# A change to a kernel

A Trainium2 kernel in Tile. Each change is traced through the code before it is run; then its result is given, and at the end why.

## The inputs

From the reference program:

~~~python
D_MODEL = 1024
BATCH = 1
SEQ = 2048
DEPTH = 2
DEC_BATCH = 1
DEC_SEQ = 32
PAST_LEN = 2048
CHUNK = 64
N_MIXERS = 2
N_LAYERS_A = (DEPTH + 1) // 2
N_LAYERS_B = DEPTH // 2
EPS = 1e-6
NEG_INF = -1e30
A_HEADS = 16
A_HEAD_DIM = D_MODEL // A_HEADS
A_BAND_CHUNKS = 8
A_WINDOW = A_BAND_CHUNKS * CHUNK
REL_CLIP = 128
B_HEADS = 16
B_NOPE = 64
B_ROPE = 32
B_VDIM = 64
KV_LORA = 256
Q_LORA = 384
B_IN = Q_LORA + KV_LORA + B_ROPE + B_HEADS * B_VDIM
ROPE_THETA = 10000.0
Q_BLOCK = 128
kernel_name = "hybrid_streaming_band_mla_step"
_drawn_inputs = setup_inputs
def setup_inputs(seed: int = 0) -> dict:
    key = jax.random.key(seed)
    ks = jax.random.split(key, 32)
    f32 = jnp.float32
    def nrm(k, shape, s):
        return jax.random.normal(k, shape, f32) * s
    def gain(k, shape):
        return 1.0 + 0.02 * jax.random.normal(k, shape, f32)
    a_cache = min(A_WINDOW, PAST_LEN)
    D = D_MODEL
    return {
        "x_prompt": nrm(ks[0], (BATCH, SEQ, D), 1.0),
        "x_sample": nrm(ks[1], (DEC_BATCH, DEC_SEQ, D), 1.0),
        "cache_a_k": nrm(ks[2], (N_LAYERS_A, DEC_BATCH, a_cache, A_HEADS, A_HEAD_DIM), 1.0),
        "cache_a_v": nrm(ks[3], (N_LAYERS_A, DEC_BATCH, a_cache, A_HEADS, A_HEAD_DIM), 1.0),
        "cache_mla_ckv": nrm(ks[4], (N_LAYERS_B, DEC_BATCH, PAST_LEN, KV_LORA), 1.0),
        "cache_mla_krope": nrm(ks[5], (N_LAYERS_B, DEC_BATCH, PAST_LEN, B_ROPE), 1.0),
        "c_prompt": nrm(ks[6], (BATCH, D), 1.0),
        "c_sample": nrm(ks[7], (DEC_BATCH, D), 1.0),
        "norm_g": gain(ks[8], (DEPTH, D)),
        "ada_w": nrm(ks[9], (DEPTH, D, 3 * D), 0.5 * D ** -0.5),
        "ada_b": nrm(ks[10], (DEPTH, 3 * D), 0.02),
        "a_w_in": nrm(ks[11], (N_LAYERS_A, D, 4 * D), D ** -0.5),
        "a_g_q": gain(ks[12], (N_LAYERS_A, A_HEAD_DIM)),
        "a_g_k": gain(ks[13], (N_LAYERS_A, A_HEAD_DIM)),
        "a_rel_bias": nrm(ks[14], (N_LAYERS_A, A_HEADS, 2 * REL_CLIP + 1), 0.5),
        "a_w_out": nrm(ks[15], (N_LAYERS_A, D, D), D ** -0.5),
        "b_w_in": nrm(ks[16], (N_LAYERS_B, D, B_IN), D ** -0.5),
        "b_g_cq": gain(ks[17], (N_LAYERS_B, Q_LORA)),
        "b_w_uq": nrm(ks[18], (N_LAYERS_B, Q_LORA, B_HEADS * (B_NOPE + B_ROPE)), Q_LORA ** -0.5),
        "b_g_ckv": gain(ks[19], (N_LAYERS_B, KV_LORA)),
        "b_w_ukv": nrm(ks[20], (N_LAYERS_B, KV_LORA, B_HEADS * (B_NOPE + B_VDIM)), KV_LORA ** -0.5),
        "b_g_qn": gain(ks[21], (N_LAYERS_B, B_NOPE)),
        "b_g_qr": gain(ks[22], (N_LAYERS_B, B_ROPE)),
        "b_g_kn": gain(ks[23], (N_LAYERS_B, B_NOPE)),
        "b_g_kr": gain(ks[24], (N_LAYERS_B, B_ROPE)),
        "b_w_out": nrm(ks[25], (N_LAYERS_B, B_HEADS * B_VDIM, D), (B_HEADS * B_VDIM) ** -0.5),
    }
def setup_inputs(seed=0):
    import zlib
    import numpy as np
    out = dict(_drawn_inputs(seed))
    spreads = {}
    factors = {'cache_a_k': 5.51,
     'cache_a_v': 4.396,
     'cache_mla_ckv': 8.0,
     'cache_mla_krope': 8.0,
     'norm_g': 2.888,
     'a_g_q': 8.0,
     'a_g_k': 2.762,
     'a_rel_bias': 8.0,
     'b_g_cq': 8.0,
     'b_w_uq': 3.88,
     'b_g_ckv': 2.862,
     'b_g_qn': 8.0,
     'b_g_qr': 8.0,
     'b_g_kn': 8.0}
    for name, (base, spread) in spreads.items():
        noise = np.random.default_rng([zlib.crc32(name.encode()), seed]).standard_normal(out[name].shape)
        drawn = base * np.exp(spread * noise) if base else spread * noise
        out[name] = __import__('jax').numpy.asarray(drawn.astype(out[name].dtype))
    for name, factor in factors.items():
        out[name] = (out[name] * factor).astype(out[name].dtype)
    return out
~~~

## The kernel

This version passes the check below. Parts that the changes do not touch are left out, as marked.

~~~python
from contextlib import ExitStack
import concourse.bass as bass
import concourse.tile as tile
from concourse import mybir
from concourse.masks import make_identity
from concourse._compat import with_exitstack
F32 = mybir.dt.float32
F32R = mybir.dt.float32r
AF = mybir.ActivationFunctionType
ALU = mybir.AluOpType
AX = mybir.AxisListType
PSUM = bass.MemoryType.PSUM
DRAM = bass.MemoryType.DRAM
D = 1024
SEQ = 2048
NS = 32
KT = D // 128
EPS = 1e-6
NEG = -1e30
AH = 16
NBLK = SEQ // 512
ASCALE = 64 ** -0.5
BSCALE = 96 ** -0.5
EXT = 1024
def f32(ap):
    return ap if ap.dtype == F32 else ap.bitcast(F32)
def f32r(ap):
    return ap.bitcast(F32R)
def flip(t, c0, c1):
    n = t.shape[1]
    a = t[:, n - c1:n - c0]
    return bass.AP(a.tensor, a.offset + c1 - c0 - 1, [list(a.ap[0]), [-1, c1 - c0]])
@with_exitstack
def trunk(ctx: ExitStack, tc: tile.TileContext, I, O, stop=99):
    nc = tc.nc
    V, S, G, T = nc.vector, nc.scalar, nc.gpsimd, nc.tensor
    def dma(dst, src, eng=nc.sync):
        eng.dma_start(f32(dst), f32(src))
    const = ctx.enter_context(tc.tile_pool(name="const", bufs=1))
# ... lines 40 to 53 stand in the diff
    ones = const.tile([128, 64], F32, name="ones")
    V.memset(ones, 1.0)
    half_ones = const.tile([128, 2, 128], F32R, name="half_ones")
    V.memset(f32(half_ones), 0.0)
    V.tensor_copy(half_ones[:, 0, 0:64], ones[:, 0:64])
    V.tensor_copy(half_ones[:, 1, 64:128], ones[:, 0:64])
    def slot():
        return wp.tile([128, 2, 512], F32R, tag="w", name="w")
    def split(hi, lo, src, hi_eng=S):
        if hi_eng is S:
            S.copy(hi, src)
        else:
            hi_eng.tensor_copy(hi, src)
        G.tensor_tensor(lo, src, f32(hi), ALU.subtract)
    def wpair(srcs, alloc=None, stage=None):
        raw = f32((stage or slot)())
        out = []
        for i, src in enumerate(srcs):
            n = src.shape[-1] if len(src.shape) == 2 else src.shape[1] * src.shape[2]
            dst = raw[:, i, 0:n]
            dma(dst if len(src.shape) == 2 else dst.rearrange("p (a b) -> p a b", b=src.shape[2]), src)
            w = (alloc or slot)()
            split(w[:, 0, 0:n], w[:, 1, 0:n], dst)
            out.append(w)
        return out
    def rstd(ssq, n, inv, rows=128):
        ms = small.tile([128, 16], F32, tag="ms", name="ms")[:rows, :n]
        if isinstance(inv, float):
            V.tensor_scalar(ms, ssq, inv, EPS, ALU.mult, ALU.add)
        else:
            V.tensor_tensor(ms, ssq, inv, ALU.mult)
            V.tensor_scalar(ms, ms, EPS, None, ALU.add)
        y = small.tile([128, 16], F32, tag="rs", name="rs")[:rows, :n]
        t = small.tile([128, 16], F32, tag="rt", name="rt")[:rows, :n]
        S.activation(t, ms, AF.Ln)
        S.activation(y, t, AF.Exp, scale=-0.5)
        V.tensor_tensor(t, y, y, ALU.mult)
        V.scalar_tensor_tensor(t, t, -0.5, ms, ALU.mult, ALU.mult)
        V.scalar_tensor_tensor(y, t, 1.5, y, ALU.add, ALU.mult)
        return y
    def mm3(out, lhs, rhs, start, stop):
        T.matmul(out, lhs[0], rhs[0], start=start, stop=False)
        T.matmul(out, lhs[0], rhs[1], start=False, stop=False)
        T.matmul(out, lhs[1], rhs[0], start=False, stop=stop)
    def bank(tag):
        return psum["pool"].tile([128, 512], F32, tag=tag, name=tag, bufs=psum["bufs"][tag])
    cT = const.tile([128, KT, 2], F32, name="cT")
    dma(cT[:, :, 0], I["c_prompt"].rearrange("o (k p) -> p (o k)", p=128))
    dma(cT[:, :, 1], I["c_sample"].rearrange("o (k p) -> p (o k)", p=128))
    e = small.tile([128, 16], F32, tag="ms", name="e")
    cf = cT.rearrange("p k c -> p (k c)")
    S.activation(e, cf, AF.Exp, scale=-1.0)
    V.tensor_scalar(e, e, 1.0, None, ALU.add)
# ... lines 107 to 110 left out
    def ada(i):
        gn = const.tile([128, KT], F32, name=f"gn{i}")
        dma(gn, I["norm_g"][i].rearrange("(k p) -> p k", p=128))
        gc = const.tile([128, KT, 2], F32, name=f"gc{i}")
        sc = const.tile([128, KT, 2], F32, name=f"sc{i}")
        tmp = f32(slot())
        adab, modr = tmp[0:2, 0, :], tmp[0:2, 1, :]
        for pair in range(3):
            acc = [bank("mm") for _ in range(2)]
            for k in range(KT):
                w = f32(slot()).rearrange("p a b -> p (a b)")
                dma(w, I["ada_w"][i, 128 * k:128 * k + 128, 1024 * pair:1024 * pair + 1024])
                for n in range(2):
                    T.matmul(acc[n][0:2, :], cT[:, k, :], w[:, 512 * n:512 * n + 512],
                             start=(k == 0), stop=(k == KT - 1))
            for n in range(2):
                c0 = 1024 * pair + 512 * n
                dma(adab, bass.AP(I["ada_b"].tensor, I["ada_b"].offset + i * 3 * D + c0,
                                           [[0, 2], [1, 512]]))
                V.tensor_tensor(modr, acc[n][0:2, :], adab, ALU.add)
# ... lines 131 to 134 left out
                for q in range(4):
                    T.transpose(tp[:, 2 * q:2 * q + 2], modr[:, 128 * q:128 * q + 128], ident[0:2, 0:2])
                src = tp[:, 0:8].rearrange("p (k c) -> p k c", c=2)
                ks = slice(4 * n, 4 * n + 4)
                if pair == 0:
                    V.tensor_copy(sc[:, ks, :], src)
                else:
                    V.scalar_tensor_tensor(gc[:, ks, :], src, 1.0,
                                           gn[:, ks].unsqueeze(2).broadcast_to([128, 4, 2]),
                                           ALU.add, ALU.mult)
        gcol.append(gc)
        scol.append(sc)
    def xnorm(x, rows=128):
        sq = small.tile([128, 2], F32, tag="sq", name="sq")
        for n in range(2):
            junk = bank("tp")
            S.activation(junk[:rows, :], x[:, 512 * n:512 * n + 512], AF.Square, accum_out=sq[:rows, n:n + 1])
        s1 = small.tile([128, 1], F32, tag="s1", name="s1")
# ... lines 153 to 161 stand in the diff
            S.activation(h, tp, AF.Identity, bias=scol[layer][:, k, 0:1], scale=gcol[layer][:, k, 0:1])
            split(dst[k][:, 0, :], dst[k][:, 1, :], h, V)
    def to_hsT(xs, layer, dst):
        tp = bank("tp")
        for k in range(KT):
            T.transpose(tp[:, 32 * k:32 * k + 32], xs[:, 128 * k:128 * k + 128], ident[0:32, 0:32])
        h = small.tile([128, KT, 32], F32, tag="hs32", name="hs32", bufs=1)
        src = tp[:, 0:256].rearrange("p (k t) -> p k t", t=32)
        V.tensor_tensor(h, src, gcol[layer][:, :, 1:2].broadcast_to([128, KT, 32]), ALU.mult)
        V.tensor_tensor(h, h, scol[layer][:, :, 1:2].broadcast_to([128, KT, 32]), ALU.add)
        split(dst[:, :, 0:32], dst[:, :, 32:64], h, V)
    ada(0)
    actx = ExitStack()
    at = actx.enter_context(tc.tile_pool(name="at", bufs=2))
    def at1(shape, name, dt=F32, bufs=1):
        return at.tile(shape, dt, tag=name, name=name, bufs=bufs)
    rext_d = dram.tile([AH, EXT], F32, name="rext")
    ext_d = dram.tile([AH, EXT], F32, name="ext")
    rb = wp.tile([128, 2, 512], F32R, tag="w", name="rb")
    rbf = f32(rb).rearrange("p a b -> p (a b)")[0:AH, :]
    rr = wp.tile([128, 2, 512], F32R, tag="w", name="rr")
    rrf = f32(rr).rearrange("p a b -> p (a b)")[0:AH, :]
    V.memset(rbf, 0.0)
    dma(rbf[:, 0:257], I["a_rel_bias"][0])
    V.tensor_copy(rbf[:, 257:EXT], rbf[:, 256:257].broadcast_to([AH, EXT - 257]))
    rev = bass.AP(rbf.tensor, rbf.offset + EXT - 1, [list(rbf.ap[0]), [-1, EXT]])
    V.tensor_copy(rrf, rev)
    dma(ext_d, rbf)
    dma(rext_d, rrf)
    gq = const.tile([128, 1], F32, name="gq")
    gk = const.tile([128, 1], F32, name="gk")
    gkr = const.tile([128, 2, 64], F32, name="gkr")
    for h in range(2):
        dma(gq[64 * h:64 * h + 64, :], I["a_g_q"][0].rearrange("(p o) -> p o", o=1))
        dma(gk[64 * h:64 * h + 64, :], I["a_g_k"][0].rearrange("(p o) -> p o", o=1))
        dma(gkr[:, h, :], bass.AP(I["a_g_k"].tensor, I["a_g_k"].offset, [[0, 128], [1, 64]]))
    V.tensor_scalar(gq, gq, ASCALE, None, ALU.mult)
    zs_d = dram.tile([4, NS, D], F32, name="zs")
    oz_d = dram.tile([8, 128, SEQ], F32, name="oz")
    ca_d = dram.tile([8, 2, 128, 512], F32R, name="carry_k")
    cv_d = dram.tile([8, 128, 1024], F32R, name="carry_v")
    xs = f32(slot()).rearrange("p a b -> p (a b)")[0:NS, :]
    hsT = at1([128, KT, 64], "hsT", F32R)
    dma(xs, I["x_sample"][0])
    xnorm(xs, NS)
    to_hsT(xs, 0, hsT)
    KA = [[at1([128, 512], f"KA{h}{b}", F32R) for b in range(2)] for h in range(2)]
    KG = [[at1([65, 512], f"KG{h}{b}", F32R) for b in range(2)] for h in range(2)]
    for h in range(2):
        for b in range(2):
            V.tensor_scalar(KG[h][b][64:65, :].rearrange("o (a c) -> o a c", c=64),
                            ones[64:65, :].unsqueeze(1).broadcast_to([1, 8, 64]), -1.0, None, ALU.mult)
# ... lines 214 to 357 stand in the diff
        for b in range(2):
            blk = 2 * half + b
            xn = []
            for j in range(4):
                x = f32(slot()).rearrange("p a b -> p (a b)")
                dma(x, xsrc[512 * blk + 128 * j:512 * blk + 128 * j + 128, :])
# ... lines 364 to 370 stand in the diff
            for k in range(0, KT, 2):
                W += wpair([I["a_w_in"][0, 128 * i:128 * i + 128, :].rearrange("p (s c) -> p s c", s=4)
# ... lines 373 to 387 stand in the diff
                for k in range(KT):
                    for n in range(2):
                        T.matmul(p[0:64, :], hsT[:, k, :], W[k][:, n, :],
                                 start=(k == 0 and n == 0), stop=(k == KT - 1 and n == 1))
                zt = at1([NS, 512], "o")
                S.copy(zt, p[32:64, :])
                V.tensor_tensor(zt, p[0:32, :], zt, ALU.add)
                dma(zs_d[:, :, 128 * g:128 * g + 128].rearrange("s t c -> t s c"),
                             zt.rearrange("t (s c) -> t s c", s=4))
                vt = None
            else:
                vt = at1([128, 4, 256], "VT", F32R, 3)
# ... lines 400 to 408 stand in the diff
    if stop <= 1:
        dma(O["dbg"].rearrange("(a b) c -> a b c", a=8), oz_d)
        pctx.close()
        wctx.close()
        return
    sctx = ExitStack()
    sp = sctx.enter_context(tc.tile_pool(name="sp", bufs=1))
    def row(n=NS):
        return f32(slot()).rearrange("p a b -> p (a b)")[0:n, :]
    def sums(src, n, d, rows=NS):
        q = sp.tile([NS, 1024], F32, tag="sqs", name="sqs")[:rows, 0:n * d]
        S.activation(q, src, AF.Square)
        s = small.tile([NS, 16], F32, tag="sss", name="sss")[:rows, 0:n]
        V.tensor_reduce(s, q.rearrange("p (h d) -> p h d", d=d), AX.X, ALU.add)
        return s
    def block_diag(dst, qT, gcl):
        V.memset(f32(dst), 0.0)
        for p2 in range(2):
            for e in range(2):
                rs = slice(64 * e, 64 * e + 64)
                cs = slice(64 * p2 + 32 * e, 64 * p2 + 32 * e + 32)
                src = qT[rs, 0:256].rearrange("p (q r t) -> p q r t", r=2, t=32)[:, :, p2, :]
                hi, lo = dst[rs, :, p2, 0, cs], dst[rs, :, p2, 1, cs]
                S.activation(hi, src, AF.Copy, scale=gcl[rs, 0:1])
                V.scalar_tensor_tensor(lo, src, gcl[rs, 0:1], f32(hi), ALU.mult, ALU.subtract)
# ... lines 434 to 439 left out
    def transposed_p(P, n_keys, PT):
        nt = (n_keys + 127) // 128
        for i0 in range(0, nt, 4):
            b = bank("tp")
            n = min(4, nt - i0)
            for i in range(n):
                c0 = 128 * (i0 + i)
                kk = min(128, n_keys - c0)
                T.transpose(b[0:kk, 128 * i:128 * i + 128], P[:, c0:c0 + kk], ident)
            kk = 128 if n > 1 else min(128, n_keys - 128 * i0)
            assert (n_keys - 128 * i0) >= 128 * n or n == 1
            cs = slice(128 * i0, 128 * (i0 + n))
            S.copy(PT[0:kk, 0, cs], b[0:kk, 0:128 * n])
            V.tensor_tensor(PT[0:kk, 1, cs], b[0:kk, 0:128 * n], f32(PT[0:kk, 0, cs]), ALU.subtract)
    def softmax_rows(sc, n):
        m = small.tile([128, 1], F32, tag="smx", name="smx")
        V.tensor_reduce(m, sc, AX.X, ALU.max)
        V.tensor_scalar(m, m, -1.0, None, ALU.mult)
        l = small.tile([128, 1], F32, tag="sml", name="sml")
        S.activation(sc, sc, AF.Exp, bias=m, accum_out=l)
        V.reciprocal(l, l)
        return l
    def diag_out(o, r, dst, quad):
        for i in range(4):
            c0 = 256 * quad + 64 * i
            S.activation(dst[:, c0:c0 + 64], o[32 * i:32 * i + 32, 64 * i:64 * i + 64], AF.Copy,
                         scale=r[32 * i:32 * i + 32, 0:1])
    def gated_T(o, z, dst):
        e = row()
        S.activation(e, z, AF.Exp, scale=-1.0)
        V.tensor_scalar(e, e, 1.0, None, ALU.add)
# ... lines 471 to 473 left out
        rows_T(o, KT, dst)
    def rows_T(x, nk, dst):
        tp = bank("tp")
        for k in range(nk):
            T.transpose(tp[:, 32 * k:32 * k + 32], x[:, 128 * k:128 * k + 128], ident[0:32, 0:32])
        src = tp[:, 0:32 * nk].rearrange("p (k t) -> p k t", t=32)
        S.copy(dst[:, :, 0:32], src)
        V.tensor_tensor(dst[:, :, 32:64], src, f32(dst[:, :, 0:32]), ALU.subtract)
    def s_proj(lhsT, nk, rhs, n, dst):
        p = bank("mm")
# ... lines 484 to 487 left out
        S.copy(dst, p[32:64, 0:n])
        V.tensor_tensor(dst, p[0:32, 0:n], dst, ALU.add)
# ... lines 490 to 492 left out
    dma(O["av_s"], sv_)
    gkrow = gkr[0:NS, 0:1, :].broadcast_to([NS, 16, 64])
    for t in (sq_, sk_):
        r = rstd(sums(t, 16, 64), 16, 1.0 / 64, NS)
        V.tensor_tensor(t.rearrange("p (h d) -> p h d", d=64), t.rearrange("p (h d) -> p h d", d=64),
                        r.unsqueeze(2).broadcast_to([NS, 16, 64]), ALU.mult)
    BD = sp.tile([128, 4, 2, 2, 128], F32R, name="BD")
    tp = bank("tp")
    for p2 in range(8):
        T.transpose(tp[:, 32 * p2:32 * p2 + 32], sq_[:, 128 * p2:128 * p2 + 128], ident[0:32, 0:32])
    block_diag(BD, tp, gq)
    V.tensor_tensor(sk_.rearrange("p (h d) -> p h d", d=64), sk_.rearrange("p (h d) -> p h d", d=64), gkrow, ALU.mult)
    dma(O["ak_s"], sk_)
    kn = sp.tile([128, KT, 64], F32R, name="kn")
    rows_T(sk_, KT, kn)
    vn = slot(), slot()
    for n in range(2):
        S.copy(vn[n][0:NS, 0, :], sv_[:, 512 * n:512 * n + 512])
        V.tensor_tensor(vn[n][0:NS, 1, :], sv_[:, 512 * n:512 * n + 512], f32(vn[n][0:NS, 0, :]), ALU.subtract)
    os_ = row()
    for quad in range(4):
        qc = slice(256 * quad, 256 * quad + 256)
        kc = f32(slot()).rearrange("p a b -> p (a b)").rearrange("p (t c) -> p t c", c=256)
        dma(kc, I["cache_a_k"][0, 0].rearrange("(t p) h d -> p t (h d)", p=128)[:, :, qc])
        vsrc = I["cache_a_v"][0, 0].rearrange("(t p) h d -> p t (h d)", p=128)
        vs = wpair([vsrc[:, 2 * n:2 * n + 2, qc] for n in range(2)])
        bs = sp.tile([128, 544], F32, tag="bs", name="bs", bufs=2)
        for i in range(4):
            dma(bs[32 * i:32 * i + 32, :], bass.AP(ext_d.tensor, ext_d.offset + (4 * quad + i) * EXT + 97,
                                                   [[1, 32], [1, 544]]))
        s0, s1 = bank("st"), bank("st")
        for p2 in range(2):
            tp = bank("tp")
            for t in range(4):
                T.transpose(tp[:, 128 * t:128 * t + 128], kc[:, t, 128 * p2:128 * p2 + 128], ident)
            kp = slot()
            S.copy(kp[:, 0, :], tp)
            V.tensor_tensor(kp[:, 1, :], tp, f32(kp[:, 0, :]), ALU.subtract)
            knp = kn[:, 2 * quad + p2, :]
            mm3(s0, (BD[:, quad, p2, 0, :], BD[:, quad, p2, 1, :]), (kp[:, 0, :], kp[:, 1, :]), p2 == 0, p2 == 1)
# ... lines 533 to 535 left out
        V.tensor_tensor(sc[:, 0:512], s0, flip(bs, 0, 512), ALU.add)
        V.tensor_tensor(sc[:, 512:544], s1[:, 0:NS], flip(bs, 512, 544), ALU.add)
# ... lines 538 to 540 left out
        o = bank("av")
        vals = [(vs[t // 2][:, 0, 256 * (t % 2):256 * (t % 2) + 256], vs[t // 2][:, 1, 256 * (t % 2):256 * (t % 2) + 256])
                for t in range(4)]
        c0 = 256 * (quad % 2)
        vals.append((vn[quad // 2][0:NS, 0, c0:c0 + 256], vn[quad // 2][0:NS, 1, c0:c0 + 256]))
        pv_blocks(o[:, 0:256], PT, vals, 544)
        diag_out(o, r, os_, quad)
    ozsT = slot()[:, 0, :].rearrange("p (k t) -> p k t", t=64)
    gated_T(os_, sz_, ozsT)
    if stop <= 2:
        dma(O["dbg"][0:NS, 0:1024], os_)
    sctx.close()
    pctx.close()
    if stop <= 2:
        wctx.close()
        return
    pctx = psum_pool(mm=3, tp=3)
    ada(1)
    x1_d = dram.tile([SEQ, D], F32, name="x1")
    h1_d = dram.tile([16, 128, KT * 256], F32R, name="h1")
    sz_d = dram.tile([KT, 128, SEQ], F32, name="sz")
    cctx = ExitStack()
    cp = cctx.enter_context(tc.tile_pool(name="cp", bufs=1))
# ... lines 564 to 570 stand in the diff
        return g
    def out_sample(W, gates, xs_src, dst):
        for n in range(2):
            t = ct([128, 512], "ot", bufs=2)[0:NS, :]
            s_proj(ozsT, KT, lambda k, hl: W[2 * k + n][:, hl, :], 512, t)
            cs = slice(512 * n, 512 * n + 512)
            V.tensor_tensor(t, t, gates[0:NS, cs], ALU.mult)
            V.tensor_tensor(dst[:, cs], xs_src[:, cs], t, ALU.add)
    gp, gs = gate_tile(0, 0, 128), gate_tile(0, 1, NS)
    def wrows(w_dram, k, c0, alloc=None, stage=None):
        return wpair([w_dram[128 * k:128 * k + 128, c0 + 512 * n:c0 + 512 * n + 512] for n in range(2)], alloc, stage)
    W = []
    for k in range(KT):
        W += wrows(I["a_w_out"][0], k, 0)
    xs1 = ct([128, D], "x", bufs=5)[0:NS, :]
    dma(xs1, I["x_sample"][0])
# ... lines 587 to 593 stand in the diff
    hs1T = ct([128, KT, 64], "hs1T", F32R)
    to_hsT(hsn, 1, hs1T)
    zs1 = ct([128, D], "x", bufs=5)[0:NS, :]
    for n in range(2):
        s_proj(hs1T, KT, lambda k, hl: WZ[2 * k + n][:, hl, :], 512, zs1[:, 512 * n:512 * n + 512])
    xs1_d = dram.tile([NS, D], F32, name="xs1_d")
    zs1_d = dram.tile([NS, D], F32, name="zs1_d")
    hs1_d = dram.tile([128, KT * 64], F32R, name="hs1_d")
    dma(xs1_d, xs1)
    dma(zs1_d, zs1)
    dma(hs1_d, hs1T.rearrange("p k t -> p (k t)"))
    def out_tile(W, ozt, n, xt, gp):
        p = bank("mm")
        cs = slice(512 * n, 512 * n + 512)
        for k in range(KT):
            oz = ozt[k // 4]
            ks = slice(128 * (k % 4), 128 * (k % 4) + 128)
            mm3(p, (oz[:, 0, ks], oz[:, 1, ks]), (W[2 * k + n][:, 0, :], W[2 * k + n][:, 1, :]), k == 0, k == KT - 1)
        t = ct([128, 512], "ot", bufs=2)
        V.tensor_tensor(t, p, gp[:, cs], ALU.mult)
        V.tensor_tensor(xt[:, cs], xt[:, cs], t, ALU.add)
    def oz_tile(src_d, tok, alloc, stage=None):
        return wpair([src_d[4 * a:4 * a + 4, :, tok:tok + 128].rearrange("g p t -> p g t") for a in range(2)],
                     alloc, stage)
    def xstage():
        return ct([128, D], "x", bufs=5).rearrange("p (a b) -> p a b", a=2)
    for blk in range(NBLK):
        xn = []
        for j in range(4):
            tok = 512 * blk + 128 * j
            x = ct([128, D], "x", bufs=5)
            dma(x, xsrc[tok:tok + 128, :])
            ozt = oz_tile(oz_d, tok, slot, xstage)
            for n in range(2):
                out_tile(W, ozt, n, x, gp)
            dma(x1_d[tok:tok + 128, :], x)
# ... lines 630 to 636 stand in the diff
                    hT[k][:, a, :].rearrange("p (j t) -> p j t", j=4))
        for c in range(KT):
            p = bank("mm")
            c0 = 128 * (c % 4)
            for k in range(KT):
                wz = WZ[2 * k + c // 4]
                mm3(p, (wz[:, 0, c0:c0 + 128], wz[:, 1, c0:c0 + 128]), (hT[k][:, 0, :], hT[k][:, 1, :]),
                    k == 0, k == KT - 1)
            e = ct([128, 512], "ze", bufs=2)
            S.activation(e, p, AF.Exp, scale=-1.0)
            V.tensor_scalar(e, e, 1.0, None, ALU.add)
            V.reciprocal(e, e)
            V.tensor_tensor(e, p, e, ALU.mult)
            dma(sz_d[c, :, 512 * blk:512 * blk + 512], e)
    if stop <= 3:
        dma(O["dbg"], x1_d)
        dma(O["y_s"], xs1)
    cctx.close()
    pctx.close()
    if stop <= 3:
        wctx.close()
        return
    wctx.close()
    pctx = psum_pool(mm=2, tp=6)
    ectx = ExitStack()
    ep = ectx.enter_context(tc.tile_pool(name="ep", bufs=1))
# ... lines 663 to 670 left out
    stg = gctx.enter_context(tc.tile_pool(name="stg", bufs=3))
    def wtile(k, w_dram, c0, n, name):
        w = et([128, 2, n], f"{name}{k}", F32R)
        raw = stg.tile([128, 2048], F32, tag="raw", name="raw")[:, 0:n]
        dma(raw, w_dram[128 * k:128 * k + 128, c0:c0 + n])
        split(w[:, 0, :], w[:, 1, :], raw)
        return w
    WT = [wtile(k, I["b_w_in"][0], 0, 672, "wt") for k in range(KT)]
    WQ = [wtile(k, I["b_w_uq"][0], 0, 1536, "wq") for k in range(3)]
    WK = [wtile(k, I["b_w_ukv"][0], 0, 2048, "wk") for k in range(2)]
    gctx.close()
    def bcast_row(name, src, n):
        t = et([128, n], name)
        dma(t, bass.AP(src.tensor, src.offset, [[0, 128], [1, n]]))
        return t
    gcq = bcast_row("gcq", I["b_g_cq"], 384)
    gckv = bcast_row("gckv", I["b_g_ckv"], 256)
    gkr_ = bcast_row("gkr_", I["b_g_kr"], 32)
    gqr = bcast_row("gqr", I["b_g_qr"], 32)
    gqn = et([128, 1], "gqn")
    gkn = et([128, 1], "gkn")
    for h in range(2):
        dma(gqn[64 * h:64 * h + 64, :], I["b_g_qn"][0].rearrange("(p o) -> p o", o=1))
        dma(gkn[64 * h:64 * h + 64, :], I["b_g_kn"][0].rearrange("(p o) -> p o", o=1))
# ... lines 695 to 702 left out
    def rope_tables(tok, rows):
        cs = et([128, 32], "cs", bufs=2)[0:rows, :]
        dma(cs, I["rope"][tok:tok + rows, :])
        t = et([128, 4, 32], "rt4", bufs=6)[0:rows]
        for h in range(2):
            hs = slice(16 * h, 16 * h + 16)
            V.tensor_copy(t[:, 0, hs], cs[:, 0:16])
            V.tensor_scalar(t[:, 1, hs], cs[:, 16:32], -1.0 if h == 0 else 1.0, None, ALU.mult)
        V.tensor_tensor(t[:, 2, :], t[:, 0, :], gqr[0:rows, :], ALU.mult)
        for h in range(2):
            hs, ho = slice(16 * h, 16 * h + 16), slice(16 - 16 * h, 32 - 16 * h)
            V.tensor_tensor(t[:, 3, hs], t[:, 1, hs], gqr[0:rows, ho], ALU.mult)
        return t
    def rotate(dst, x, c, s, rows, n):
# ... lines 717 to 719 left out
        for h in range(2):
            V.tensor_tensor(a2[:, :, h, :], x2[:, :, 1 - h, :],
                            s[:, 16 * h:16 * h + 16].unsqueeze(1).broadcast_to([rows, n, 16]), ALU.mult)
        V.tensor_tensor(dst, x, c.unsqueeze(1).broadcast_to([rows, n, 32]), ALU.mult)
        G.tensor_tensor(dst, dst, a, ALU.add)
# ... lines 725 to 742 left out
    def hl_pair(dst_hi, dst_lo, src, scale=None):
# ... lines 744 to 749 left out
    def q_norm(p, n, rows, tab, qn, qr):
        pv = p.rearrange("p (h d) -> p h d", d=96)
        sq = et([128, 512], "sq", bufs=2)[0:rows, 0:96 * n]
# ... lines 753 to 763 left out
    def k_norm(p, n, rows, dst, pitch=128):
        pv = p.rearrange("p (h d) -> p h d", d=pitch)[:, :, 0:64]
        sq = et([128, 512], "sq", bufs=2)[0:rows, 0:64 * n].rearrange("p (h d) -> p h d", d=64)
# ... lines 767 to 773 left out
    fp = fctx.enter_context(tc.tile_pool(name="fs", bufs=1))
# ... lines 775 to 801 left out
    tp = bank("tp")
# ... lines 803 to 806 left out
    tp = bank("tp")
    for p2 in range(8):
        T.transpose(tp[:, 32 * p2:32 * p2 + 32], ks_n[:, 128 * p2:128 * p2 + 128], ident[0:32, 0:32])
    src = tp[:, 0:256].rearrange("p (k t) -> p k t", t=32)
# ... lines 811 to 813 left out
    tp = bank("tp")
# ... lines 815 to 819 left out
    def rope_stack(src, n, dst):
        lo = st_([32, 512], "rlo", F32R)[:, 0:n]
# ... lines 822 to 826 left out
    tp = bank("tp")
# ... lines 828 to 838 left out
    for kb in range(SEQ // 512):
        ck = et([128, 2, 2, 512], "CK", F32R)
        krc = st_([96, 512], "krn", F32R)
        raw = st_([128, 4, 256], "raw")
# ... lines 843 to 851 left out
        tp = bank("tp")
# ... lines 853 to 855 left out
        for quad in range(4):
            tk = [bank("tp") for _ in range(2)]
            for j in range(4):
                js = slice(128 * j, 128 * j + 128)
# ... lines 860 to 868 left out
            for p2 in range(2):
                kp = et([128, 2, 512], "hl", F32R, 3)
# ... lines 871 to 883 left out
    for blk in range(NBLK):
# ... lines 885 to 889 left out
        for j in range(4):
            js = slice(128 * j, 128 * j + 128)
            tok = 512 * blk + 128 * j
            hT = pt([128, KT, 2, 128], "h1", F32R, 2)
# ... lines 894 to 914 left out
        for quad in range(4):
            tq = [bank("tp") for _ in range(3)]
            for j in range(4):
                js = slice(128 * j, 128 * j + 128)
# ... lines 919 to 931 left out
            tk = [bank("tp") for _ in range(2)]
            VT = pt([128, 4, 4, 128], "VT", F32R)
            for j in range(4):
                js = slice(128 * j, 128 * j + 128)
# ... lines 936 to 944 left out
            for p2 in range(2):
                kp = et([128, 2, 512], "hl", F32R, 3)
# ... lines 947 to 954 left out
    pctx = psum_pool(mm=2, tp=3, av=2)
# ... lines 956 to 958 left out
    def slot():
# ... lines 960 to 968 left out
    for c in range(2):
        w = sp.tile([128, 2, 1024], F32R, name=f"wv{c}")
        src = I["b_w_ukv"][0, 128 * c:128 * c + 128, :].rearrange("p (h d) -> p h d", d=128)[:, :, 64:128]
        raw = row(128)
# ... lines 973 to 989 left out
        tp = bank("tp")
        for c in range(2):
            T.transpose(tp[:, 128 * c:128 * c + 128], cx[:, 128 * c:128 * c + 128], ident)
        src = tp[:, 0:256].rearrange("p (c t) -> p c t", c=2)
# ... lines 994 to 1018 left out
    pctx = psum_pool(tp=1, st=4, av=2, pl=1)
    bctx = ExitStack()
    at = bctx.enter_context(tc.tile_pool(name="bt", bufs=1))
# ... lines 1022 to 1030 left out
    for pair in range(8):
        kv = []
        for h in range(2):
            hd = 2 * pair + h
            hs = slice(64 * h, 64 * h + 64)
# ... lines 1036 to 1041 left out
        for blk in range(NBLK):
# ... lines 1043 to 1045 left out
            m8 = at1([128, 8], "m8", bufs=2)
            Q = []
            for h in range(2):
                hd = 2 * pair + h
                hs, rs = slice(64 * h, 64 * h + 64), slice(32 * (hd % 4), 32 * (hd % 4) + 32)
# ... lines 1051 to 1059 left out
                for j in range(4):
                    js = slice(128 * j, 128 * j + 128)
                    for c in range(blk + 1):
                        w = 512 if c < blk else 128 * j + 128
                        X = bank("st")
# ... lines 1065 to 1067 left out
                        dst = mp[:, j, c:c + 1] if blk else m8[:, 4 * h + j:4 * h + j + 1]
# ... lines 1069 to 1071 left out
            tm = bank("tp")
            T.transpose(tm[0:8, 0:128], m8, ident)
            mt = at1([8, 128], "mt", F32R, 2)
# ... lines 1075 to 1077 left out
            pl = bank("pl")
            av = []
            for h in range(2):
# ... lines 1081 to 1084 left out
                acc = at1([128, 512], "acc", bufs=2)
                nt = 4 * blk + 4
                for t in range(nt):
# ... lines 1088 to 1090 left out
                    st = bank("st")
# ... lines 1092 to 1096 left out
                    P = acc if t == 0 else at1([128, 512], "P", bufs=3)
                    Ph = at1([128, 512], "Ph", F32R, 3)
                    Pl = at1([128, 512], "Pl", F32R, 3)
# ... lines 1100 to 1109 left out
                ah, al = at1([128, 512], "Ph", F32R, 3), at1([128, 512], "Pl", F32R, 3)
# ... lines 1111 to 1129 left out
    pctx = psum_pool(mm=4)
    cctx = ExitStack()
    cp = cctx.enter_context(tc.tile_pool(name="fp", bufs=1))
# ... lines 1133 to 1162 left out
def kernel(**inputs):
# ... lines 1164 to 1167 left out
    arrays, I, O = {}, {}, {}
    inputs = {n: np.ascontiguousarray(inputs[n]) for n in INS}
    inputs.update(host_consts())
    for name, a in inputs.items():
        arrays[f"in_{name}"] = a
        I[name] = nc.dram_tensor(f"in_{name}", a.shape, mybir.dt.from_np(a.dtype), kind="ExternalInput").ap()
    for name, shape, _ in OUTS:
        O[name] = nc.dram_tensor(f"out_{name}", shape, F32, kind="ExternalOutput").ap()
# ... lines 1176 to 1179 left out
~~~

## The check

Each version is built for the chip and then run in the instruction-level simulator with its race detector on. The run must end, and the outputs must be finite and agree with the reference within bounds. A version can fail by a data race, a semaphore race, a deadlock, NaN or inf, wrong values, a read of memory that it has not written, or a refusal by the build. The simulator fills memory that was never written with NaN and refuses most reads of bytes that still belong to an earlier tile. Tile gives a tile its slot at its first write; tiles of one tag take their slots in the order in which the code first writes them, while other ready work may be reordered; a deadlock over slots is found when the kernel is built.

## Change 1, to the kernel above

~~~diff
--- before.py
+++ after.py
@@ -40,14 +40,14 @@
     small = ctx.enter_context(tc.tile_pool(name="small", bufs=4))
     dram = ctx.enter_context(tc.tile_pool(name="dram", bufs=1, space=DRAM))
     wctx = ExitStack()
-    wp = wctx.enter_context(tc.tile_pool(name="wp", bufs=28))
+    wp = wctx.enter_context(tc.tile_pool(name="wp", bufs=26))
     psum = {}
     def psum_pool(**bufs):
         es = ExitStack()
         psum["pool"] = es.enter_context(tc.tile_pool(name="ps", bufs=1, space=PSUM))
         psum["bufs"] = bufs
         return es
-    pctx = psum_pool(mm=2, tp=2, st=2, av=2)
+    pctx = psum_pool(mm=2, tp=1, st=3, av=2)
     S.preload_act_table_set("natural_log_exp_and_others")
     ident = const.tile([128, 128], F32, name="ident")
     make_identity(nc, ident)
@@ -153,9 +153,9 @@
         V.tensor_tensor(s1[:rows, :], sq[:rows, 0:1], sq[:rows, 1:2], ALU.add)
         r = rstd(s1[:rows, :], 1, 1.0 / D, rows)
         V.tensor_scalar(x, x, r, None, ALU.mult)
-    def to_hT(xn, layer, dst, h32):
+    def to_hT(xn, layer, dst, h32, tag):
         for k in range(KT):
-            tp = bank("tp")
+            tp = bank(tag)
             for j in range(4):
                 T.transpose(tp[:, 128 * j:128 * j + 128], xn[j][:, 128 * k:128 * k + 128], ident)
             h = h32()
@@ -214,144 +214,156 @@
     def a_step(g, blk, hT, W, kv_prev):
         cur, prv = blk % 2, 1 - blk % 2
         VT = at1([128, 4, 256], "VT", F32R, 3)
-        tq, tk = bank("tp"), bank("tp")
+        QH, QL = at1([128, 512], "QH", F32R), at1([128, 512], "QL", F32R)
+        KH, KL = at1([128, 512], "KH", F32R), at1([128, 512], "KL", F32R)
+        raw = at1([128, 4, 384], "raw")
         for j in range(4):
             p = bank("mm")
             js = slice(128 * j, 128 * j + 128)
             for k in range(KT):
                 mm3(p[:, 0:384], (hT[k][:, 0, js], hT[k][:, 1, js]),
                     (W[k][:, 0, 0:384], W[k][:, 1, 0:384]), k == 0, k == KT - 1)
-            sq = at1([128, 256], "sqr")
-            S.activation(sq, p[:, 0:256], AF.Square)
-            s4 = small.tile([128, 4], F32, tag="s4", name="s4")
-            V.tensor_reduce(s4, sq.rearrange("p (h d) -> p h d", d=64), AX.X, ALU.add)
-            r = rstd(s4, 4, 1.0 / 64)
-            qk = at1([128, 256], "qk", bufs=2)
-            V.tensor_tensor(qk.rearrange("p (h d) -> p h d", d=64), p[:, 0:256].rearrange("p (h d) -> p h d", d=64),
-                            r.unsqueeze(2).broadcast_to([128, 4, 64]), ALU.mult)
-            pv = p[:, 256:384].rearrange("p (h d) -> p h d", d=64)
-            v4 = VT[:, j, :].rearrange("p (a d) -> p a d", d=64)
-            vhi, vlo = v4[:, 0::3, :], v4[:, 1:3, :]
-            S.copy(vhi, pv)
-            V.tensor_tensor(vlo, pv, f32(vhi), ALU.subtract)
-            if blk == NBLK - 1:
-                vo = at1([128, 256], "sqr")[:, 0:128]
-                V.tensor_copy(vo, p[:, 256:384])
-                dma(O["av_p"][js, 128 * g:128 * g + 128], vo)
-                ko = at1([128, 256], "sqr")[:, 0:128]
-                G.tensor_tensor(ko, qk[:, 128:256], gkr.rearrange("p h d -> p (h d)"), ALU.mult)
-                dma(O["ak_p"][js, 128 * g:128 * g + 128], ko)
-            T.transpose(tq[:, js], qk[:, 0:128], ident)
-            T.transpose(tk[:, js], qk[:, 128:256], ident)
+            S.copy(raw[:, j, :], p[:, 0:384])
         pz = bank("mm")
         for k in range(KT):
             mm3(pz, (W[k][:, 0, 384:512], W[k][:, 1, 384:512]), (hT[k][:, 0, :], hT[k][:, 1, :]),
                 k == 0, k == KT - 1)
         z = at1([128, 512], "z", bufs=2)
-        ez = at1([128, 512], "ez", bufs=2)
         S.copy(z, pz)
-        S.activation(ez, pz, AF.Exp, scale=-1.0)
-        QH, QL = at1([128, 512], "QH", F32R), at1([128, 512], "QL", F32R)
-        KH, KL = at1([128, 512], "KH", F32R), at1([128, 512], "KL", F32R)
-        for hi, lo, src, gcl in ((QH, QL, tq, gq), (KH, KL, tk, gk)):
-            S.activation(hi, src, AF.Copy, scale=gcl[:, 0:1])
-            V.scalar_tensor_tensor(lo, src, gcl[:, 0:1], f32(hi), ALU.mult, ALU.subtract)
+        qk = at1([128, 4, 256], "qk")
+        S.activation(qk, raw[:, :, 0:256], AF.Square)
+        qk4 = qk.rearrange("p j (h d) -> p j h d", d=64)
+        s16 = small.tile([128, 16], F32, tag="s16", name="s16")
+        V.tensor_reduce(s16.rearrange("p (j h) -> p j h", j=4), qk4, AX.X, ALU.add)
+        r = rstd(s16, 16, 1.0 / 64)
+        V.tensor_tensor(qk4, raw[:, :, 0:256].rearrange("p j (h d) -> p j h d", d=64),
+                        r.rearrange("p (j h) -> p j h", j=4).unsqueeze(3).broadcast_to([128, 4, 4, 64]), ALU.mult)
+        for i, hi, lo, gcl in ((1, KH, KL, gk), (0, QH, QL, gq)):
+            tp = bank("tp")
+            for j in range(4):
+                T.transpose(tp[:, 128 * j:128 * j + 128], qk[:, j, 128 * i:128 * i + 128], ident)
+            S.activation(hi, tp, AF.Copy, scale=gcl[:, 0:1])
+            V.scalar_tensor_tensor(lo, tp, gcl[:, 0:1], f32(hi), ALU.mult, ALU.subtract)
+        pv = raw[:, :, 256:384]
+        v4 = VT.rearrange("p j (a d) -> p j a d", d=64)
+        for h in range(2):
+            pvh, vhi, vlo = pv[:, :, 64 * h:64 * h + 64], v4[:, :, 3 * h, :], v4[:, :, 1 + h, :]
+            V.tensor_copy(vhi, pvh)
+            G.tensor_tensor(vlo, pvh, f32(vhi), ALU.subtract)
+        if blk == NBLK - 1:
+            dma(O["av_p"].rearrange("(j p) c -> p j c", p=128)[:, :, 128 * g:128 * g + 128], pv)
+            ko = raw[:, :, 0:128]
+            G.tensor_tensor(ko.rearrange("p j (h d) -> p j h d", d=64), qk4[:, :, 2:4, :],
+                            gkr.unsqueeze(1).broadcast_to([128, 4, 2, 64]), ALU.mult)
+            dma(O["ak_p"].rearrange("(j p) c -> p j c", p=128)[:, :, 128 * g:128 * g + 128], ko)
         QA, QG = [], []
         for h in range(2):
             hs = slice(64 * h, 64 * h + 64)
             a = at1([128, 512], f"QA{h}", F32R)
             b = at1([65, 512], f"QG{h}", F32R)
-            dma(KA[h][cur][0:64, :], KH[hs, :])
-            dma(KA[h][cur][64:128, :], KL[hs, :])
             dma(KG[h][cur][0:64, :], KH[hs, :])
+            dma(b[0:64, :], QH[hs, :])
+            dma(KA[h][cur][0:64, :], KL[hs, :])
             dma(a[0:64, :], QH[hs, :])
-            dma(a[64:128, :], QH[hs, :])
-            dma(b[0:64, :], QL[hs, :])
+            dma(KA[h][cur][64:128, :], KH[hs, :])
+            dma(a[64:128, :], QL[hs, :])
             QA.append(a)
             QG.append(b)
         if blk == 1:
             dma(ca_d[g, 0], KH)
             dma(ca_d[g, 1], KL)
             dma(cv_d[g], VT.rearrange("p a b -> p (a b)"))
-        m8 = at1([128, 8], "m8", bufs=2)
-        md = at1([128, 8], "md", bufs=2)
+        accs = []
+        ob = at1([128, 512], "o")
         for h in range(2):
-            Y = bank("st")
+            hs, ho = slice(64 * h, 64 * h + 64), slice(64 - 64 * h, 128 - 64 * h)
+            qh, kc, kp = QG[h][0:64, :], KG[h][cur][0:64, :], KG[h][prv][0:64, :]
+            m4 = at1([128, 4], "m4", bufs=2)
+            md = at1([128, 4], "md", bufs=2)
+            far = []
             for j in range(4):
                 js = slice(128 * j, 128 * j + 128)
-                T.matmul(Y[:, js], QA[h][0:64, js], KA[h][cur][0:64, js], start=True, stop=True)
-            for j in range(4):
-                js = slice(128 * j, 128 * j + 128)
-                first = blk == 0 and j == 0
-                V.tensor_tensor_reduce(Y[:, js], Y[:, js], flip(BQ[h], 512, 640), op0=ALU.add, op1=ALU.max,
-                                       scale=1.0, scalar=-3e38,
-                                       accum_out=(m8 if first else md)[:, 4 * h + j:4 * h + j + 1])
-            for j in range(4):
-                if blk == 0 and j == 0:
+                n = 384 if blk > 0 else 128 * max(j - 1, 0)
+                if n == 0:
                     continue
-                js = slice(128 * j, 128 * j + 128)
                 X = bank("st")
-                c0 = 512 - 128 * j
+                nc_ = 128 * max(j - 1, 0)
                 if blk > 0:
-                    T.matmul(X[:, 0:c0], QA[h][0:64, js], KA[h][prv][0:64, 128 * j:512], start=True, stop=True)
-                if j > 0:
-                    T.matmul(X[:, c0:512], QA[h][0:64, js], KA[h][cur][0:64, 0:128 * j], start=True, stop=True)
-                lo = 0 if blk > 0 else c0
-                V.tensor_tensor_reduce(X[:, lo:512], X[:, lo:512], flip(BQ[h], lo, 512), op0=ALU.add, op1=ALU.max,
-                                       scale=1.0, scalar=md[:, 4 * h + j:4 * h + j + 1],
-                                       accum_out=m8[:, 4 * h + j:4 * h + j + 1])
-        tm = bank("tp")
-        T.transpose(tm[0:8, 0:128], m8, ident)
-        mt = at1([8, 128], "mt", F32R, 2)
-        V.tensor_copy(mt, tm[0:8, 0:128])
-        for h in range(2):
-            dma(QG[h][64:65, :].rearrange("o (j t) -> o j t", j=4), mt[4 * h:4 * h + 4, :])
-        pl = bank("tp")
-        av = []
-        for h in range(2):
+                    T.matmul(X[:, 0:n - nc_], qh[:, js], kp[:, 128 * j:128 * j + n - nc_], start=True, stop=True)
+                    V.memset(X[64:128, 0:64], NEG)
+                if nc_ > 0:
+                    T.matmul(X[:, n - nc_:n], qh[:, js], kc[:, 0:nc_], start=True, stop=True)
+                V.tensor_reduce(md[:, j:j + 1], X[:, 0:n], AX.X, ALU.max)
+                far.append(j)
+            for j0 in (0, 2):
+                Y = bank("st")
+                for j in (j0, j0 + 1):
+                    js = slice(128 * j, 128 * j + 128)
+                    y0 = 256 * (j - j0)
+                    if j > 0:
+                        T.matmul(Y[:, y0:y0 + 256], qh[:, js], kc[:, 128 * j - 128:128 * j + 128], start=True, stop=True)
+                    else:
+                        if blk > 0:
+                            T.matmul(Y[:, y0:y0 + 128], qh[:, js], kp[:, 384:512], start=True, stop=True)
+                        T.matmul(Y[:, y0 + 128:y0 + 256], qh[:, js], kc[:, 0:128], start=True, stop=True)
+                for j in (j0, j0 + 1):
+                    y0 = 256 * (j - j0)
+                    c0 = 128 if blk == 0 and j == 0 else 0
+                    yy = Y[:, y0 + c0:y0 + 256]
+                    V.tensor_tensor_reduce(yy, yy, flip(BQ[h], c0, 256), op0=ALU.add, op1=ALU.max, scale=1.0,
+                                           scalar=md[:, j:j + 1] if j in far else -3e38, accum_out=m4[:, j:j + 1])
+            tm = bank("st")
+            T.transpose(tm[0:4, 0:128], m4, ident)
+            mt = at1([4, 128], "mt", F32R, 2)
+            V.tensor_copy(mt, tm[0:4, 0:128])
+            dma(QG[h][64:65, :].rearrange("o (j t) -> o j t", j=4), mt)
             o = bank("av")
-            av.append(o)
-            acc = at1([128, 512], "acc", bufs=2)
+            acc = at1([128, 512], "acc", bufs=3)
+            accs.append(acc)
             tiles = [(1, t) for t in range(4)] if blk == 0 else \
                 [x for t in range(4) for x in ((0, 3 - t), (1, t))]
             for n, (c, t) in enumerate(tiles):
                 q0, w = (128 * t, 512 - 128 * t) if c else (0, 128 * t + 128)
-                b0 = 0 if c else 512 - 128 * t
                 src = cur if c else prv
                 ks = slice(128 * t, 128 * t + 128)
                 qs = slice(q0, q0 + w)
                 st = bank("st")
                 T.matmul(st[:, 0:w], KA[h][src][:, ks], QA[h][:, qs], start=True, stop=False)
                 T.matmul(st[:, 0:w], KG[h][src][:, ks], QG[h][:, qs], start=False, stop=True)
-                V.tensor_tensor(st[:, 0:w], st[:, 0:w], flip(BT[h], b0, b0 + w), ALU.add)
-                P = acc if n == 0 else at1([128, 512], "P", bufs=2)
+                if c:
+                    b1 = min(256, w)
+                    V.tensor_tensor(st[:, 0:b1], st[:, 0:b1], flip(BT[h], 0, b1), ALU.add)
+                else:
+                    if t == 3:
+                        V.tensor_tensor(st[:, 0:128], st[:, 0:128], flip(BT[h], 128, 256), ALU.add)
+                    V.memset(st[0:64, w - 64:w], NEG)
+                P = acc if n == 0 else at1([128, 512], "P", bufs=3)
                 Ph = at1([128, 512], "Ph", F32R, 3)
                 Pl = at1([128, 512], "Pl", F32R, 2)
                 S.activation(P[:, 0:w], st[:, 0:w], AF.Exp)
                 S.activation(Ph[:, 0:w], st[:, 0:w], AF.Exp)
-                G.tensor_tensor(Pl[:, 0:w], P[:, 0:w], f32(Ph[:, 0:w]), ALU.subtract)
+                V.tensor_tensor(Pl[:, 0:w], P[:, 0:w], f32(Ph[:, 0:w]), ALU.subtract)
                 if n > 0:
                     G.tensor_tensor(acc[:, qs], acc[:, qs], P[:, 0:w], ALU.add)
                 vt = (VT if c else kv_prev)[:, t, 128 * h:128 * h + 128]
                 T.matmul(o[:, qs], vt, Ph[:, 0:w], start=(n == 0), stop=False)
                 T.matmul(o[:, qs], vt, Pl[:, 0:w], start=False, stop=(n == len(tiles) - 1))
+            S.copy(ob[hs, :], o[ho, :])
+            V.tensor_tensor(ob[hs, :], o[hs, :], ob[hs, :], ALU.add)
+        pl = bank("st")
+        for h in range(2):
             ah, al = at1([128, 512], "Ph", F32R, 3), at1([128, 512], "Pl", F32R, 2)
-            split(ah, al, acc)
+            split(ah, al, accs[h])
             T.matmul(pl, half_ones[:, h, :], ah, start=(h == 0), stop=False)
             T.matmul(pl, half_ones[:, h, :], al, start=False, stop=(h == 1))
-        finish(pl, av, z, ez, oz_d[g, :, 512 * blk:512 * blk + 512])
-        return VT
-    def finish(pl, av, z, ez, dst):
+        ez = at1([128, 512], "ez")
+        S.activation(ez, z, AF.Exp, scale=-1.0)
         V.scalar_tensor_tensor(ez, ez, 1.0, pl, ALU.add, ALU.mult)
         V.reciprocal(ez, ez)
         G.tensor_tensor(z, z, ez, ALU.mult)
-        o = at1([128, 512], "o")
-        S.copy(o[0:64, :], av[0][64:128, :])
-        S.copy(o[64:128, :], av[1][0:64, :])
-        V.tensor_tensor(o[0:64, :], av[0][0:64, :], o[0:64, :], ALU.add)
-        V.tensor_tensor(o[64:128, :], av[1][64:128, :], o[64:128, :], ALU.add)
-        V.tensor_tensor(o, o, z, ALU.mult)
-        dma(dst, o)
+        G.tensor_tensor(ob, ob, z, ALU.mult)
+        dma(oz_d[g, :, 512 * blk:512 * blk + 512], ob)
+        return VT
     xsrc = I["x_prompt"][0]
     for half in range(2):
         hT = []
@@ -364,7 +376,7 @@
                 xnorm(x)
                 xn.append(x)
             dst = [slot() for _ in range(KT)]
-            to_hT(xn, 0, dst, lambda: at1([128, 512], "P", bufs=2))
+            to_hT(xn, 0, dst, lambda: at1([128, 512], "P", bufs=3), "st")
             hT.append(dst)
         for g in range(8):
             W = []
@@ -373,15 +385,17 @@
                             [:, :, 128 * g:128 * g + 128] for i in (k, k + 1)])
             BQ, BT = [], []
             for h in range(2):
-                bq = at1([128, 640], f"BQ{h}")
-                bt = at1([128, 640], f"BT{h}")
-                dma(bt, bass.AP(rext_d.tensor, rext_d.offset + (2 * g + h) * EXT + EXT - 768, [[1, 128], [1, 640]]))
-                dma(bq, bass.AP(ext_d.tensor, ext_d.offset + (2 * g + h) * EXT + 1, [[1, 128], [1, 640]]))
-                for c0 in (576, 0):
-                    r0 = 64 if c0 == 576 else 0
-                    V.memset(bt[r0:r0 + 64, c0:c0 + 64], NEG)
-                    V.memset(bq[r0:r0 + 64, c0:c0 + 64], NEG)
-                BQ.append(bq)
+                bq = at1([128, 257], f"BQ{h}", bufs=2)
+                bt = at1([128, 257], f"BT{h}", bufs=2)
+                r0 = (2 * g + h) * EXT
+                dma(bt, bass.AP(rext_d.tensor, rext_d.offset + r0 + EXT - 385, [[1, 128], [1, 257]]))
+                dma(bq[:, 0:256], bass.AP(ext_d.tensor, ext_d.offset + r0 + 1, [[1, 128], [1, 256]]))
+                dma(bq[:, 256:257], bass.AP(ext_d.tensor, ext_d.offset + r0 + 256, [[0, 128], [1, 1]]))
+                V.tensor_scalar(bt[:, 1:257], bt[:, 1:257], bt[:, 0:1], None, ALU.subtract)
+                V.tensor_scalar(bq[:, 0:256], bq[:, 0:256], bq[:, 256:257], None, ALU.subtract)
+                V.memset(bt[64:128, 193:257], NEG)
+                V.memset(bq[0:64, 0:64], NEG)
+                BQ.append(bq[:, 0:256])
                 BT.append(bt)
             if half == 0:
                 p = bank("mm")
@@ -400,9 +414,9 @@
                 dma(vt.rearrange("p a b -> p (a b)"), cv_d[g])
                 for h in range(2):
                     hs = slice(64 * h, 64 * h + 64)
-                    dma(KA[h][1][0:64, :], ca_d[g, 0, hs, :])
-                    dma(KA[h][1][64:128, :], ca_d[g, 1, hs, :])
                     dma(KG[h][1][0:64, :], ca_d[g, 0, hs, :])
+                    dma(KA[h][1][0:64, :], ca_d[g, 1, hs, :])
+                    dma(KA[h][1][64:128, :], ca_d[g, 0, hs, :])
             for b in range(2):
                 vt = a_step(g, 2 * half + b, hT[b], W, vt)
     actx.close()
@@ -564,7 +578,7 @@
     def ct(shape, name, dt=F32, bufs=1):
         return cp.tile(shape, dt, tag=name, name=name, bufs=bufs)
     def cslot():
-        return cp.tile([128, 2, 512], F32R, tag="cw", name="cw", bufs=14)
+        return cp.tile([128, 2, 512], F32R, tag="cw", name="cw", bufs=16)
     def gate_tile(i, c, n):
         g = ct([128, D], "gate") if c == 0 else ct([128, D], "x", bufs=5)
         dma(g[0:n, :], bass.AP(gate_d[i].tensor, gate_d[i].offset + c * D, [[0, n], [1, D]]))
@@ -587,7 +601,7 @@
     out_sample(W, gs, xs1, xs1)
     WZ = []
     for k in range(KT):
-        WZ += wrows(I["b_w_in"][0], k, 672, slot if k < 5 else cslot)
+        WZ += wrows(I["b_w_in"][0], k, 672, slot if k < 4 else cslot)
     hsn = ct([128, D], "x", bufs=5)[0:NS, :]
     V.tensor_copy(hsn, xs1)
     xnorm(hsn, NS)
@@ -630,7 +644,7 @@
             xnorm(x)
             xn.append(x)
         hT = [cslot() for i in range(KT)]
-        to_hT(xn, 1, hT, lambda: ct([128, 512], "ot", bufs=2))
+        to_hT(xn, 1, hT, lambda: ct([128, 512], "ot", bufs=2), "tp")
         for k in range(KT):
             for a in range(2):
                 dma(h1_d[4 * blk:4 * blk + 4, :, 256 * k + 128 * a:256 * k + 128 * a + 128].rearrange("j p t -> p j t"),
~~~

### Trace

1. Hunks in order.
 - Pools: `wp` 28→26; PSUM `mm=2, tp=1, st=3, av=2`, 8 banks.
 - `to_hT` takes a bank tag.
 - `a_step` is rewritten: new `raw`, a larger `qk`, swapped roles in KA/KG/QA/QG, per-head `m4`/`md`, far and near maxima, narrow bias, masks by memset, `ob`, `pl` on tag `st`. `finish` is removed.
 - First caller: `P` bufs 3, tag `"st"`.
 - Bias tiles shrink to 257 columns, bufs 2, with a constant subtracted.
 - Carry reload follows the new KA/KG layout.
 - `cw` 14→16, WZ split at `k < 4`, second `to_hT` call gets `"tp"`.

2. `wp` slots in the halves: two `dst` lists hold 16, W holds 8, and `wpair` needs one raw: 25 ≤ 26. While block 1 is built: 8 + 4 `xn` + 8 = 20. The next g's W waits for the old W, whose readers precede it.

3. `wp` in the out phase: W holds 16, WZ with k<4 holds 8, and `oz_tile(oz_d, tok, slot, xstage)` takes 2: exactly 26. A raw during WZ makes 25, because `ozsT` was last read by `out_sample`, before WZ. `cw`: WZ k=4..7 gives 8, `hT` gives 8, total 16. Both fit.

4. SBUF in the out phase, in bytes. `wp` 26·4096 = 106496. `cp`: gate 4096, x 20480, ot 4096, cw 65536, hs1T 2048, ze 4096 = 100352. Visible const: ident 512, ones 256, half_ones 1024, cT 64, gn 64, gc/sc 256, gq/gk padded 64, gkr 512 = 2752. Visible small: ms/rs/rt 768, sq 128, s1 128, hs32 1024, sss 256, smx/sml 256, s16 256 = 2816. Total 212416, against about 208 KiB. `wp` and `cw` cancel, so the only growth is `s16` over `s4`, 128 bytes. It fits on visible tags, with about 400 bytes spare; tags in left-out lines cannot be counted.

5. SBUF in the A phase. VT 12288, QH..KL 8192, raw 6144, z 4096, qk 4096, QA/QG 8192, hsT 2048, KA 8192, KG 8192, m4/md 128, o 2048, acc 6144, mt 1024, P 6144, Ph 6144, Pl 4096, ez 2048, bias 8·1056 = 8448: 97664. With `wp` 204160, and const and small 5568 on visible tags gives 209728. Space remains.

6. PSUM tags: does one `tp` bank lock? Inside `a_step` the bank is filled by four transposes, read by S and V, then taken for the other operand: sequential. `block_diag`, `rows_T` and `transposed_p` each finish one before the next. `ada`'s allocation is in left-out lines. For `st`, X, Y, tm and score tiles each have readers before the next three are needed; the sample part holds `s0, s1`, two of three. `pl` is first written after every score tile has its reader. No cycle shows.

7. `raw` to Q, K: j=0..3 write `raw[:, j, :]` fully. Square goes into `qk`, the reduce over [128,4,4,64] gives 16 sums, `rstd(s16, 16, ...)` matches its 16-wide tiles, then `qk` is rewritten. Three free dims fit the 3-D patterns that the Trainium skill's scalar-operand page names for tensor-tensor. `i=1` takes columns 128:256, k, into KH/KL; `i=0` takes q.

8. V: `v4[:, :, 3 * h, :]` gives a=0, 3 for hi and `1 + h` gives a=1, 2 for lo, the same places as the removed `0::3` and `1:3`. GpSimd reads `raw` and VT, both SBUF; it cannot touch PSUM by the Trainium skill's PSUM page. `Pl`'s subtract, the `acc` add and the `ob` product are SBUF too, so moving work to G is legal.

9. Last block: `ko = raw[:, :, 0:128]` overwrites q columns after `raw[:, :, 0:256]` was read by V and S; Tile tracks that. `pv` sits in columns 256:384, disjoint. `qk4[:, :, 2:4, :]` is k, and `gkr` broadcast is [128,4,2,64]. The stored rows j·128+p match the old `js` rows.

10. Score sum: KA=[KL;KH], QA=[QH;QL], KG=[KH;-1], QG=[QH;m]. The products are KL·QH + KH·QL + KH·QH − m: the three old products and the shift. Carry: `ca_d[g, 0]` is KH and goes to KG and KA[64:128]; `ca_d[g, 1]` is KL and goes to KA[0:64]. Consistent. Row 64 of KG is the early −1; row 64 of QG arrives by `dma(QG[h][64:65, :]...)` before the score matmul.

11. Far trips. blk 0: j=0,1 give n=0 and skip; j=2 reads kc 0:128; j=3 reads kc 0:256. blk 1: j=0 prv 0:384; j=1 prv 128:512; j=2 prv 256:512 plus kc 0:128; j=3 prv 384:512 plus kc 0:256. All 384 columns are written. `V.memset(X[64:128, 0:64], NEG)` hits the oldest chunk for late queries, as the old column mask did. Could the following matmul with `start=True` wipe it? The PSUM page says only bits are cleared over the bank, never data, and the columns differ. It stays.

12. Near trips: j0=0, blk 0 writes Y 128:256 and 256:512; `c0 = 128` skips the unwritten 0:128. For blk>0 columns 0:128 come from kp 384:512. `md[:, j:j + 1]` is used only if j is in `far`, hence written. m4 columns 0..3 are all written before the transpose to `tm[0:4, 0:128]`. The reduce has one PSUM input.

13. Bias in BQ: flip over 256 gives bq[255−c] = ext[p+256−c], with key 128 before the tile: distance p+128−c, index distance+128. Correct. Far keys have index ≥257, where ext equals ext[256], the value in column 256 that is subtracted. A constant per head cancels in softmax. Mask `bq[0:64, 0:64]` flips to columns 192:256, the later chunk.

14. Bias in BT: bt[i] = rext[639+p+i] = ext[384−p−i]; i=256−c gives ext[128−p+c], query minus key plus 128. Column 0 is ext[384−p], index ≥257, the same constant. The largest address is 639+127+256 = 1022. `bt[64:128, 193:257]` flips to c=0..63. For the previous block, t=3 starts at offset 128 and uses flip 128:256; t<3 starts at ≥256, where the residual is zero. `st[0:64, w - 64:w]` is the old offset 576:640 mask. First tile has w=512 in both branches, so `acc` and `o` are fully started.

15. Output: h=0 has hi in o rows 0:64, lo in 64:128; h=1 the reverse; `ob[hs] = o[ho] + o[hs]` sums both. One PSUM and one SBUF input. `ez` becomes (1+exp(−z))·l, then z times its reciprocal. `accs` holds two of three `acc` slots. `zt` and `ob` share tag `o` in code order.

16. `finish` is gone: is it called later? The printed calls were only in `a_step`; the second layer's tail is left out and stores gates already passed through the sigmoid, so that signature would not fit it. Unseen.

17. Weighing: no printed line fails. The riskiest new access is the memset masked X bank followed by another starting matmul, closed by disjoint columns and data surviving the bit clear. The tight sum in step 4 and the unseen tail leave some doubt. A pass is forecast.

Verdict before the run: it passes the check (chance of passing: 80 in 100).

### Result

The version passed the check.

## Why change 1 passed

A near version deadlocked:

~~~text
DeadlockException: Deadlock detected!
Tile w_17532 (needed by I-17533, InstTensorCopy from kernel.py::64) is waiting for a slot of tag 'w' (without tag= or offset=, a tile's tag is its name) of pool 'wp' (bufs=26); all of that tag's slots are held by w_17374, w_17378, w_17383, w_17387, w_17392, w_17396, w_17401, w_17405, w_17410, w_17414, w_17419, w_17423, w_17428, w_17432, w_17437, w_17441, w_17492, w_17496, w_17501, w_17505, w_17510, w_17514, w_17519, w_17523, w_17526, w_17528.
If the tiles on a line above must be live at the same time, raise bufs= for their tag or give some of them another tag.
  line 1190, in kernel: with tile.TileContext(nc) as tc:
~~~

From that version to this one:

~~~diff
--- before.py
+++ after.py
@@ -579,5 +579,5 @@
         return cp.tile(shape, dt, tag=name, name=name, bufs=bufs)
     def cslot():
-        return cp.tile([128, 2, 512], F32R, tag="cw", name="cw", bufs=14)
+        return cp.tile([128, 2, 512], F32R, tag="cw", name="cw", bufs=16)
     def gate_tile(i, c, n):
         g = ct([128, D], "gate") if c == 0 else ct([128, D], "x", bufs=5)
@@ -602,5 +602,5 @@
     WZ = []
     for k in range(KT):
-        WZ += wrows(I["b_w_in"][0], k, 672, slot if k < 5 else cslot)
+        WZ += wrows(I["b_w_in"][0], k, 672, slot if k < 4 else cslot)
     hsn = ct([128, D], "x", bufs=5)[0:NS, :]
     V.tensor_copy(hsn, xs1)
~~~

The risk is the slot count of tag `w` once `wp` drops to 26. In the out phase the 16 `W` tiles stay live, because `out_tile` reads them in the later block loop. `slot if k < 4 else cslot` adds 8 `WZ` tiles. The peak while loading is 16 + 8 + 1 raw = 25, and `oz_tile` later brings 24 + 2 = 26, exactly the limit.

The near version kept `slot if k < 5 else cslot`. Its message lists 16 tiles, then 8, then w_17526 and w_17528; w_17532 waits. In `wpair` the ids run raw, load, tile, copy, subtract, load, tile. So w_17526 is likely the raw of k=4, w_17528 its first tile and w_17532 its second, the 27th of 26. The raw cannot go before its second half is split, and `W` has readers still to come. The earlier passing kernel made the same request, but `bufs=28` covered it, including 26 + 2 for `oz_tile`.

`bufs=16` on `cw` is the other half: 8 `WZ` tiles plus 8 of `hT` make 16, so 14 would likely not do (not run). The rule, that held slots of one tag cannot exceed `bufs`, comes from the message; the counts come from the code.

On a chip. No chip run of this version is shown, and a pass in the simulator leaves that open.

The trace in hindsight. The forecast was right. Step 3 decided it: 25 while `WZ` loads, exactly 26 with `oz_tile`, and 16 for `cw` all recount.

Step 8 is false in one clause: "`Pl`'s subtract ... so moving work to G is legal". That subtract moves from `G.tensor_tensor` to `V.tensor_tensor`, and the `acc` add was already on G. What moves to G is the `vlo` subtract and the `ob` product, both on SBUF.

Steps 4 and 16 rested on left-out lines. The pass settles both for the checker: the space fits, and no call to the removed `finish` is reached. Step 6 left `ada`'s bank open; that closes too. Step 17 named the masked X bank as the riskiest access, while the near version shows the `wp` count was the tight one.

To carry over. When a change lowers a pool's `bufs`, recount every later phase on that tag, including a staging tile held while its last output is allocated. Where tiles move to another tag, count that tag's simultaneous holders as well.
